# A change to a kernel

A Trainium2 kernel in raw Bass. Each change is traced through the code before it is run; then its result is given, and at the end why.

## The inputs

From the reference program:

~~~python
D_MODEL = 1024
BATCH = 1
SEQ = 128
DEPTH = 4
DEC_BATCH = 1
DEC_SEQ = 256
PAST_LEN = 128
GRID_W = 64
N_MIXERS = 3
N_ATTN_LAYERS = (DEPTH + 2) // 3
N_CONV_LAYERS = (DEPTH + 1) // 3
N_HGRN_LAYERS = DEPTH // 3
N_MOD = 9
N_NORMS = 6
D_FF = 2816
FFN_RES = 0.5
ATTN_HEADS = 16
ATTN_KV_HEADS = 4
ATTN_GROUPS = ATTN_HEADS // ATTN_KV_HEADS
HEAD_DIM = 64
ATTN_DIM = ATTN_HEADS * HEAD_DIM
WINDOW = 128
BLOCK = 128
ATTN_SCALE = HEAD_DIM ** -0.5
ROPE_BASE = 10000.0
ROPE_PAIRS_PER_AXIS = HEAD_DIM // 4
CONV_WIDTH = 3
HGRN_HEADS = 8
HGRN_DK = 128
HGRN_DV = D_MODEL // HGRN_HEADS
HGRN_FD = HGRN_HEADS * HGRN_DK
CHUNK = 16
EPS = 1e-6
kernel_name = 'hybrid_diffusion_prefix_trunk_step'
_drawn_inputs = setup_inputs
def setup_inputs(seed: int = 0) -> dict:
    key = jax.random.key(seed)
    ks = jax.random.split(key, 24)
    nrm = lambda k, shape, s: jax.random.normal(k, shape, jnp.float32) * s
    D = D_MODEL
    qkv_dim = ATTN_DIM + 2 * ATTN_KV_HEADS * HEAD_DIM
    return {
        'x_prompt': nrm(ks[0], (BATCH, SEQ, D), 1.0),
        'x_sample': nrm(ks[1], (DEC_BATCH, DEC_SEQ, D), 1.0),
        'cache_k': nrm(ks[2], (DEC_BATCH, N_ATTN_LAYERS, PAST_LEN, ATTN_KV_HEADS, HEAD_DIM), 1.0),
        'cache_v': nrm(ks[3], (DEC_BATCH, N_ATTN_LAYERS, PAST_LEN, ATTN_KV_HEADS, HEAD_DIM), 1.0),
        'state_hgrn': nrm(ks[4], (DEC_BATCH, N_HGRN_LAYERS, 2, HGRN_HEADS, HGRN_DK, HGRN_DV), 0.5),
        'c': nrm(ks[5], (DEC_BATCH, D), 1.0),
        'c_ctx': nrm(ks[6], (D,), 1.0),
        'w_ada': nrm(ks[7], (DEPTH, D, N_MOD * D), 0.5 * D ** -0.5),
        'b_ada': nrm(ks[8], (DEPTH, N_MOD * D), 0.01),
        'norm_g': 1.0 + nrm(ks[9], (DEPTH, N_NORMS, D), 0.05),
        'w_ffn_in': nrm(ks[10], (DEPTH, 2, D, 2 * D_FF), D ** -0.5),
        'w_ffn_out': nrm(ks[11], (DEPTH, 2, D_FF, D), D_FF ** -0.5),
        'w_attn_qkv': nrm(ks[12], (N_ATTN_LAYERS, D, qkv_dim), D ** -0.5),
        'w_attn_o': nrm(ks[13], (N_ATTN_LAYERS, ATTN_DIM, D), ATTN_DIM ** -0.5),
        'attn_sink': nrm(ks[14], (N_ATTN_LAYERS, ATTN_HEADS), 1.0),
        'w_conv_in': nrm(ks[15], (N_CONV_LAYERS, D, 3 * D), D ** -0.5),
        'conv_w': nrm(ks[16], (N_CONV_LAYERS, CONV_WIDTH, D), CONV_WIDTH ** -0.5),
        'conv_b': nrm(ks[17], (N_CONV_LAYERS, D), 0.01),
        'w_conv_out': nrm(ks[18], (N_CONV_LAYERS, D, D), D ** -0.5),
        'w_hgrn_in': nrm(ks[19], (N_HGRN_LAYERS, D, 3 * HGRN_FD + 2 * D), D ** -0.5),
        'hgrn_lb': nrm(ks[20], (2, DEPTH, HGRN_FD), 1.0),
        'hgrn_norm_g': 1.0 + nrm(ks[21], (N_HGRN_LAYERS, HGRN_DV), 0.05),
        'w_hgrn_out': nrm(ks[22], (N_HGRN_LAYERS, D, D), D ** -0.5),
    }
def setup_inputs(seed=0):
    import zlib
    import numpy as np
    out = dict(_drawn_inputs(seed))
    spreads = {}
    factors = {'state_hgrn': 8.0, 'attn_sink': 8.0, 'conv_b': 22.205, 'hgrn_norm_g': 17.066}
    for name, (base, spread) in spreads.items():
        noise = np.random.default_rng([zlib.crc32(name.encode()), seed]).standard_normal(out[name].shape)
        drawn = base * np.exp(spread * noise) if base else spread * noise
        out[name] = jnp.asarray(drawn.astype(out[name].dtype))
    for name, factor in factors.items():
        out[name] = (out[name] * factor).astype(out[name].dtype)
    return out
~~~

## The kernel

This version passes the check below. Parts that the changes do not touch are left out, as marked.

~~~python
from contextlib import ExitStack
import numpy as np
import concourse.bass as bass
from concourse import mybir
F32 = mybir.dt.float32
F32R = mybir.dt.float32r
I32 = mybir.dt.int32
ALU = mybir.AluOpType
ACT = mybir.ActivationFunctionType
AX_X = mybir.AxisListType.X
P = 128
D = 1024
# ... lines 13 to 15 left out
NT = T // P
# ... lines 17 to 81 left out
def build(nc, ins, outs, n_sub=12):
    W = ins
    sub_kind = ["ffn", "attn", "ffn", "ffn", "conv", "ffn", "ffn", "hgrn", "ffn", "ffn", "attn", "ffn"][:n_sub]
# ... lines 85 to 129 left out
    for s in range(N_SUB):
        mine, srcs = ffn_blocks(s) if sub_kind[s] == "ffn" else mixer_blocks(s)
# ... lines 132 to 146 left out
    def ffn_number(s):
        return sub_kind[:s].count("ffn")
# ... lines 149 to 165 left out
    for s in range(N_SUB):
        for u in range(*units_of[s]):
            if sub_kind[s] != "ffn":
# ... lines 169 to 265 left out
    h_lo_last, y_made, y_var_made, y_r_made, hn_made, hn_turned = (
        sem("h_lo_last"), sem("y_made"), sem("y_var_made"), sem("y_r_made"), sem("hn_made"), sem("hn_turned"))
    hf_low, hf_high = sem("hf_low"), sem("hf_high")
    h_low_made, h_high_made, h_lo_made = sem("h_low_made"), sem("h_high_made"), sem("h_lo_made")
# ... lines 270 to 728 left out
    def gp_attn(gp, s):
        G = nc.gpsimd
        a, mi = attn_number(s), mixer_number(s)
        def cosine(n):
            kind, i = ROPE_ORDER[n]
            gp.wait_ge(rope_rot, ROPE * a + n + 1)
            if kind == "k":
                gp.wait_ge(k_dup_copied, KVH * a + i + 1)
            G.tensor_tensor(rope_dst(n), rope_dst(n), cos_t, ALU.mult).then_inc(rope_cos, 1)
        def low_part(c):
            gp.wait_ge(mix_hi_made, DC * mi + c + 1)
            G.tensor_tensor(o_lo[:, c, :], tmp[:, 2 + c % 2, :], o_hi[:, c, :].bitcast(F32),
                            ALU.subtract).then_inc(o_lo_made, 1)
        gp.wait_ge(attn_in, 16 * 5 * (a + 1))
# ... lines 743 to 788 left out
    def gp_mix(gp, ph, i):
        G = nc.gpsimd
        if ph.kind == "conv_g":
            for j in range(4):
                c = 4 * i + j
                gp.wait_ge(mix_hi_made, DC * mixer_number(ph.s) + c + 1)
                G.tensor_tensor(o_lo[:, c, :], tmp[:, j, :], o_hi[:, c, :].bitcast(F32),
                                ALU.subtract).then_inc(o_lo_made, 1)
    def gp_core(gp, s):
        if sub_kind[s] == "hgrn":
            gp_hgrn_core(gp, s)
        elif sub_kind[s] == "attn":
            gp_attn(gp, s)
# ... lines 802 to 1207 left out
    def gp_hgrn_core(gp, s):
        G = nc.gpsimd
        mi = mixer_number(s)
        gp.wait_ge(mods_made, units_end[s])
        def decays(z, i, lv):
            h = 2 * i + z
            if lv == 0:
                need(gp, q_step[z], Q_STEPS * i)
                gp.wait_ge(scr_done[z], SCORE_STEPS * i + 1)
# ... lines 1217 to 1220 left out
            else:
                gp.wait_ge(t_step[z], T_STEPS * i + 1 + lv)
# ... lines 1223 to 1225 left out
        def level(z, i, lv):
            h = 2 * i + z
            if lv < LOW:
                gp.wait_ge(scr_done[z], SCORE_STEPS * i + 1)
                gp.wait_ge(woven_made[z], LOW * i + lv + 1)
            else:
                gp.wait_ge(scr_done[z], SCORE_STEPS * i + 2 + lv)
            need(gp, k_step[z], K_STEPS * i + 2 * lv)
            if lv > 0:
                gp.wait_ge(t_step[z], T_STEPS * i + 1 + lv)
# ... lines 1236 to 1238 left out
        def norm_root(z, i):
            gp.wait_ge(var_read[z], i + 1)
            G.tensor_tensor(hg_r[z][:, 4:4 + NT], hg_r[z][:, 0:NT], m_half, ALU.pow).then_inc(root_made[z], 1)
        def low_part(z, i):
            h = 2 * i + z
            gp.wait_ge(mix_hi_made, DC * mi + h + 1)
# ... lines 1245 to 1276 left out
    def _(sp):
# ... lines 1278 to 1307 left out
        def sub_layer(s):
            b0 = first_block[s]
            slabs = {}
            if sub_kind[s] == "ffn":
# ... lines 1312 to 1314 left out
            for b in range(n_blocks(s)):
                if s > 0 or b >= 4:
                    load_block(b0 + b)
                for u, k in slabs.get(b, ()):
                    if s > 0 and sub_kind[s - 1] == "attn":
                        sp.wait_ge(pv_done, DC * (attn_number(s - 1) + 1))
                    load_ada(u, k)
                if sub_kind[s] == "attn":
                    for u in range(*units_of[s]):
                        load_unit(s, u, b)
                if sub_kind[s] == "ffn":
                    if b == n_blocks(s) - 3:
                        write_gains(s)
                elif b == (3 if sub_kind[s] == "attn" else 12):
                    sp_core_start(sp, s)
                elif sub_kind[s] == "hgrn" and b % SLOTS == 4 and b > 2 * SLOTS:
                    i = b // SLOTS - 2
                    sp_hgrn_state_out(sp, i)
                    sp_hgrn_state_in(sp, i + 1)
            if sub_kind[s] != "ffn":
                write_gains(s)
            if sub_kind[s] == "attn":
                sp_core(sp, s)
                sp.wait_ge(prob_made, HEADS * (attn_number(s) + 1))
                sp.wait_ge(pt_done, HEADS * attn_number(s) + HEADS - 1)
            if sub_kind[s] == "hgrn":
                for z in range(2):
                    sp.wait_ge(scr_done[z], SCORE_STEPS * (PAIRS - 1) + 1 + LOW)
            read_gains(s)
            if sub_kind[s] == "hgrn":
                sp_core(sp, s)
        def first_slabs(ns):
            for n in ns:
                sp.dma_start(ada_first[n][:, :], ada_src(direct_units[n // DC], n % DC)).then_inc(ada_first_in[n], 16)
        first_slabs(range(3))
        sp.dma_start(base_k[:, :], ins["k_base"]).then_inc(consts_in, 16)
        for r0, nr, src in ((CW, 24, W["conv_w"].rearrange("l j (r p) -> (l j r) p", p=P)),
                            (CB, 8, W["conv_b"].rearrange("l (r p) -> (l r) p", p=P)),
                            (CC, 8, W["c"].rearrange("b (r p) -> (b r) p", p=P)),
                            (CX, 8, W["c_ctx"].rearrange("(r p) -> r p", p=P)),
                            (LB, 64, W["hgrn_lb"].rearrange("d l (r p) -> (d l r) p", p=P)),
                            (NG, 1, W["hgrn_norm_g"])):
            sp.dma_start(vin[r0:r0 + nr, 5, :], src).then_inc(vec_in, 16)
        first_slabs(range(3, 5))
        sp.dma_start(y[:, 0, :], W["x_prompt"][0]).then_inc(x_in, 16)
        sp.dma_start(y[:, 1:3, :], W["x_sample"][0].rearrange("(t p) d -> p t d", p=P)).then_inc(x_in, 16)
        first_slabs(range(5, 2 * DC))
        for b in range(4):
            load_block(b)
        for s in range(N_SUB):
            sub_layer(s)
        def store(dst, t):
            for n in range(2):
                sp.wait_ge(y_made, 2 * NT * (N_SUB - 1) + 2 * t + n + 1)
                sp.dma_start(dst[:, columns(n)], y[:, t, columns(n)]).then_inc(out_stored, 16)
        store(outs["y_prompt"][0], 0)
        for t in (1, 2):
            store(outs["y_sample"][0, (t - 1) * P:t * P, :], t)
        sp.wait_ge(out_stored, 16 * (2 * NT + stores_until(N_SUB)))
    @blk.tensor
    def _(pe):
        mm = nc.tensor.matmul
        def in_block(b, bank):
            pe.wait_ge(w_lo_made, b + 1)
            out = psum[bank][:, 0:T]
            for k in range(DC):
                wh = w_hi[:, b % RING, k * P:(k + 1) * P]
                wl = w_lo[:, b % RING, k * P:(k + 1) * P]
                mm(out, wh, h_hi[:, k, :], start=(k == 0), stop=False)
                mm(out, wh, h_lo[:, k, :], start=False, stop=False)
                last = mm(out, wl, h_hi[:, k, :], start=False, stop=(k == DC - 1))
            last.then_inc(block_done, 1)
        def first_blocks(s, banks):
            b0, n = first_block[s], 2 * NT * (s + 1)
            for pair in range(DC // 2):
                pe.wait_ge(h_low_made if pair < 2 else h_high_made, n - 1 + pair % 2)
                rest = slice(P, T)
                for j, bank in enumerate(banks):
                    if pair == 0:
                        pe.wait_ge(w_lo_made, b0 + j + 1)
                    for k in (2 * pair, 2 * pair + 1):
                        for w in (w_hi, w_lo):
                            mm(psum[bank][:, rest], w[:, (b0 + j) % RING, k * P:(k + 1) * P], h_hi[:, k, rest],
                               start=False, stop=False, skip_group_check=True)
            for half in (1, 0):
                pe.wait_ge(h_lo_made, (NT - 1) * (2 * (s + 1) - half))
                pe.wait_ge(h_lo_last, 2 * (s + 1) - half)
                for j, bank in enumerate(banks):
                    for k in range(4 * half, 4 * half + 4):
                        last = mm(psum[bank][:, 0:T], w_hi[:, (b0 + j) % RING, k * P:(k + 1) * P], h_lo[:, k, :],
                                  start=False, stop=(k == 3), skip_group_check=True)
                    if half == 0:
                        last.then_inc(block_done, 1)
        def first_tile(s, ks=range(DC)):
            b0 = first_block[s]
            places = [(k, j) for k in ks for j in range(2)]
            if s == 0:
                places = [(k, j) for j in range(2) for k in range(DC)]
            for k, j in places:
                pe.wait_ge(h_low_made if k < 4 else h_high_made, 2 * NT * s + 2)
                pe.wait_ge(w_lo_made, b0 + j + 1)
                for w in (w_hi, w_lo):
                    mm(psum[first_banks(s)[j]][:, 0:P], w[:, (b0 + j) % RING, k * P:(k + 1) * P], h_hi[:, k, 0:P],
                       start=(k == 0 and w is w_hi), stop=False, skip_group_check=True)
        def first_banks(s):
            return (6, 7) if sub_kind[s] == "ffn" else (0, 1)
        def out_half(b, t, n, hi, lo, opens, closes):
            out = psum[2 * t + n][:, :]
            mm(out, hi[:, tokens(t)], w_hi[:, b % RING, columns(n)], start=opens, stop=False)
            mm(out, hi[:, tokens(t)], w_lo[:, b % RING, columns(n)], start=False, stop=False)
            return mm(out, lo[:, tokens(t)], w_hi[:, b % RING, columns(n)], start=False, stop=closes)
        def moving_out(s, c):
            if sub_kind[s] == "ffn":
                return h2_hi[:, c % H2, :], h2_lo[:, c % H2, :]
            return o_hi[:, c, :], o_lo[:, c, :]
        def out_ready(s, c):
            if sub_kind[s] == "ffn":
                pe.wait_ge(h2_lo_made, FC * ffn_number(s) + c + 1)
            else:
                pe.wait_ge(o_lo_made, DC * mixer_number(s) + c + 1 + CREDIT)
        def out_block(s, c, b, tiles=range(NT)):
            pe.wait_ge(w_lo_made, b + 1)
            out_ready(s, c)
            hi, lo = moving_out(s, c)
            for t in tiles:
                for n in range(2):
                    last = out_half(b, t, n, hi, lo, c == 0, False)
            if t == NT - 1:
                last.then_inc(block_done, 1)
        def turn_normed(e, t, parts=range(2)):
            for half in parts:
                pe.wait_ge(hn_made, 2 * (NT * e + t) + half + 1)
                for k in range(4 * half, 4 * half + 4):
                    last = nc.tensor.transpose(psum[2 * t + half][:, k % 4 * P:(k % 4 + 1) * P],
                                               hn[:, t % 2, k * P:(k + 1) * P], ident)
                last.then_inc(hn_turned, 1)
        def out_tail(s, chunks, b):
            e = s + 1
            order = [(n, i) for n in range(2) for i in range(TAIL)]
            late_last = [(n, i) for n in range(2) for i in range(TAIL - 1)] + [(0, TAIL - 1), (1, TAIL - 1)]
            for t in range(NT):
                for n, i in late_last if t == 0 else order:
                    if t == 0 and n == 0:
                        pe.wait_ge(w_lo_made, b + i + 1)
                        out_ready(s, chunks[i])
                    hi, lo = moving_out(s, chunks[i])
                    last = out_half(b + i, t, n, hi, lo, False, i == TAIL - 1)
                    if t == NT - 1 and n == 1:
                        last.then_inc(block_done, 1)
                    elif i == TAIL - 1:
                        last.then_inc(acc_done, 1)
                    if t == NT - 1 and n == 0 and i == 0 and e < N_SUB:
                        turn_normed(e, 0, (0,) if sub_kind[e] == "ffn" else range(2))
            if e < N_SUB:
                if sub_kind[e] == "ffn":
                    turn_normed(e, 0, (1,))
                else:
                    turn_normed(e, 1)
                if sub_kind[s] == "ffn":
                    pe.wait_ge(a_read, FC * (ffn_number(s) + 1))
                    pe.wait_ge(b_read, FC * (ffn_number(s) + 1))
                    need(pe, mods_made, units_end[s])
                if sub_kind[e] == "ffn":
                    first_tile(e, (0,))
                    turn_normed(e, 1)
                    first_tile(e, (1, 2, 4, 5, 6, 3))
                    turn_normed(e, 2)
                    first_tile(e, (7,))
                else:
# ... lines 1484 to 1515 left out
        def ffn(s):
# ... lines 1517 to 1571 left out
        for half in range(4):
# ... lines 1573 to 1591 left out
        for s in range(N_SUB):
            if sub_kind[s] == "ffn":
                ffn(s)
# ... lines 1595 to 1597 left out
    def _(act):
# ... lines 1599 to 1608 left out
            need(act, ada_turned, turned_ahead(u))
            A(ada_rows[:, :], psum[bank][:, 0:ADA_COLS], ACT.Copy).then_inc(rows_copied, 1)
        def ffn(s):
            b0, n0 = first_block[s], FC * ffn_number(s)
            split_to = 6
            for f in range(FC):
                for b in range(split_to, at_a(f) + 6):
                    split(b0 + b)
                split_to = max(split_to, at_a(f) + 6)
                act.wait_ge(block_done, b0 + at_a(f) + 1)
                need(act, b_read, n0 + f - 1)
                A(tmp[:, f % 2, :], psum[6][:, 0:T], ACT.Silu).then_inc(a_read, 1)
                split(b0 + split_to)
                split_to += 1
            for b in range(split_to, n_blocks(s) + 2):
                split(b0 + b)
        def mixer(s):
            b0, n_in = first_block[s], in_blocks[s]
            if sub_kind[s] == "attn":
                load_table(ACT.Exp)
                act_attn(act, s, split, ada_copy)
            for ph in phases[s]:
                if ph.kind == "hgrn":
                    act_hgrn(act, s, split)
                if ph.kind in ("hgrn", "qkv"):
                    continue
                for i in range(ph.groups):
                    for half in range(2):
                        act_mix(act, ph, i, half)
                        p = ph.block0 - b0 + 4 * i + 2 * half
                        split(b0 + p + 6)
                        split(b0 + p + 7)
            for c in range(6, DC - TAIL + 6):
                split(b0 + n_in + c)
        def out_squares(e, t, n):
            s = e - 1
            if t < NT - 1 or n == 0:
                act.wait_ge(acc_done, acc_number(s, t, n))
            else:
                act.wait_ge(block_done, first_block[e])
            number = square_number(e, t, n, False)
            act.wait_ge(squares_made, number - 2)
            A(junk[number % 3], psum[2 * t + n][:, :], ACT.Square, scale=1.0 / 32,
              accum_out=o_ss[:, 2 * t + n:2 * t + n + 1]).then_inc(squares_made, 1)
        def y_squares(e, t):
            for n in range(2):
                if e == 0:
                    act.wait_ge(x_in, 32)
                else:
                    act.wait_ge(y_made, 2 * (NT * (e - 1) + t) + n + 1)
                number = square_number(e, t, n, True)
                need(act, squares_made, number - 2)
                A(junk[number % 3], y[:, t, columns(n)], ACT.Square, scale=1.0 / 32,
                  accum_out=y_ss[:, 2 * t + n:2 * t + n + 1]).then_inc(squares_made, 1)
        def modulate(e, t, half):
            act.wait_ge(hn_turned, 2 * (NT * e + t) + half + 1)
            act.wait_ge(s_ready, e + 1)
            act.wait_ge(mods_made, 3 * e + 2)
            if t == NT - 1 and half == 0:
                act.wait_ge(h_low_made, 2 * NT * (e + 1))
            g = group_of(t)
            for k in range(4 * half, 4 * half + 4):
                last = A(hf[:, t, k, :], psum[2 * t + half][:, k % 4 * P:(k % 4 + 1) * P], ACT.Identity,
                         bias=mod[:, 3 * e * DC + k, g:g + 1], scale=s_cols[:, k, g:g + 1])
            last.then_inc(hf_high if half else hf_low, 1)
        def load_table(function):
            A(small[:, 28:29], ones[:, 0:1], function)
        def boundary(e):
            if e > 0 and sub_kind[e - 1] in ("attn", "hgrn"):
                load_table(ACT.Silu)
            if e == N_SUB:
                for t in range(NT):
                    out_squares(e, t, 0)
                    out_squares(e, t, 1)
            elif e > 0:
                out_squares(e, 0, 0)
                out_squares(e, 0, 1)
                y_squares(e, 0)
                out_squares(e, 1, 0)
                out_squares(e, 1, 1)
# ... lines 1689 to 1698 stand in the diff
            else:
                y_squares(e, 0)
                ada_copy(2, 6)
                y_squares(e, 1)
                y_squares(e, 2)
                ada_copy(0, 6)
                for t in range(NT - 1):
                    modulate(e, t, 0)
                    modulate(e, t, 1)
                modulate(e, 2, 1)
                modulate(e, 2, 0)
            if e < N_SUB:
                for b in range(2, 6):
                    split(first_block[e] + b)
        def turn_copy(n, dst, src):
            act.wait_ge(turn_done, n + 1)
            A(dst, src, ACT.Copy).then_inc(turn_copied_a, 1)
        bias_rows = W["b_ada"].rearrange("l (r p) -> (l r) p", p=P)
        gain_rows = W["norm_g"].rearrange("l n (r p) -> (l n r) p", p=P)
        for n, (src, r0, nr) in enumerate(((bias_rows, 0, 128), (bias_rows, 128, 128), (bias_rows, 256, 32),
                                           (gain_rows, 0, 128), (gain_rows, 128, 64))):
            act.dma_start(vin[0:nr, n, :], src[r0:r0 + nr, :]).then_inc(vec_in, 16)
        for n, dst in ((1, b_cols[:, 128:256]), (3, g_cols[:, 0:128]), (5, misc[:, :])):
            turn_copy(n, dst, psum[n % 4][:, 0:VEC_ROWS[n]])
        act.wait_ge(turn_copied_a, 3)
        act.wait_ge(cond_made, 1)
        A(cond[:, :, 0], misc[:, CX:CX + DC], ACT.Silu).then_inc(cond_made, 1)
        A(cond[:, :, 1], misc[:, CC:CC + DC], ACT.Silu).then_inc(cond_made, 1)
        for s in range(N_SUB):
            boundary(s)
            if sub_kind[s] == "ffn":
                ffn(s)
            else:
                mixer(s)
        boundary(N_SUB)
    @blk.vector
    def _(dve):
        V = nc.vector
        def split(b):
            if b >= len(blocks):
                return
            dve.wait_ge(w_hi_made, b + 1)
            V.tensor_tensor(w_lo[:, b % RING, :], raw[:, b % RAW, :], w_hi[:, b % RING, :].bitcast(F32),
                            ALU.subtract).then_inc(w_lo_made, 1)
        def round_first(b):
            dve.wait_ge(raw_landed[b % RAW], 16 * (b // RAW + 1))
            V.tensor_copy(w_hi[:, b % RING, :], raw[:, b % RAW, :]).then_inc(w_hi_made, 1)
        def ada_add(half, bank):
            u = half // 2
            dve.wait_ge(ada_used, 2 * direct_units.index(u) + 2)
            dve.wait_ge(rows_copied, direct_units.index(u) + 1)
            V.tensor_tensor(ada_rows[:, :], psum[bank][:, 0:ADA_COLS], ada_rows[:, :], ALU.add).then_inc(rows_made, 1)
        def fold_slab(u, k):
            n = slab_number[u, k]
            dve.wait_ge(ada_landed[n % (DC // 2)], 16 * (n // (DC // 2) + 1))
            if k == 0:
                need(dve, sums_made, sum_number[u] - 1)
            for g in range(2):
                slab, c, acc = ada_raw[:, n % (DC // 2), :], cond[:, k, g:g + 1], fold[:, g, :]
                if k == 0:
                    V.tensor_scalar(acc, slab, c, None, ALU.mult).then_inc(fold_made, 1)
                else:
                    dve.wait_ge(fold_made, fold_number[u, k] - 3 + g)
                    V.scalar_tensor_tensor(out=acc, in0=slab, scalar=c, in1=acc, op0=ALU.mult,
                                           op1=ALU.add).then_inc(fold_made, 1)
        def fold_sum(u):
            dve.wait_ge(fold_made, fold_number[u, DC - 1])
            need(dve, ada_turned, u)
            V.tensor_reduce(fold_sums[:, :, :], fold[:, :, :].rearrange("p g (b i) -> p g b i", i=32), AX_X, ALU.add,
                            apply_transpose=True).then_inc(sums_made, 1)
        def mod_add(u, bank, at=0):
            dve.wait_ge(ada_turned, turned_ahead(u) + 1)
            bias = b_cols[:, mod_cols(u)].unsqueeze(2).to_broadcast([P, DC, 2])
            V.tensor_tensor(mod[:, mod_cols(u), :], psum[bank][:, at:at + 2 * DC].rearrange("p (c g) -> p c g", g=2),
                            bias, ALU.add).then_inc(mods_made, 1)
        def ffn(s):
            b0, n0 = first_block[s], FC * ffn_number(s)
            sums, folds = sums_of(s), folds_of(s)
            split_to = 6
            for f in range(FC):
# ... lines 1779 to 1805 left out
                if ph.kind in ("hgrn", "qkv"):
                    continue
                for i in range(ph.groups):
                    for half in range(2):
                        dve_mix(dve, ph, i, half)
                        p = ph.block0 - b0 + 4 * i + 2 * half
                        split(b0 + p + 6)
                        split(b0 + p + 7)
            for c in range(6, DC - TAIL + 6):
                split(b0 + n_in + c)
        def variance(ss, var, t, made):
            V.tensor_scalar(var[:, t:t + 1], ss[:, 2 * t:2 * t + 1], EPS, ss[:, 2 * t + 1:2 * t + 2], ALU.add,
                            ALU.add).then_inc(made, 1)
        def gated(e, t, n):
            s = e - 1
            dve.wait_ge(g_landed, 16 * e)
            dve.wait_ge(squares_made, square_number(e, t, n, False) + 1)
            V.tensor_tensor(og[:, t % 2, columns(n)], psum[2 * t + n][:, :], g_rows[:, group_of(t), columns(n)],
                            ALU.mult).then_inc(og_made, 1)
        def out_variance(e, t):
            dve.wait_ge(squares_made, square_number(e, t, 1, False) + 1)
            variance(o_ss, o_var_t, t, o_var_made)
        def residual(e, t):
            dve.wait_ge(og_made, 2 * (NT * (e - 1) + t) + 2)
            dve.wait_ge(o_r_made, NT * (e - 1) + t + 1)
            for n in range(2):
                V.scalar_tensor_tensor(out=y[:, t, columns(n)], in0=og[:, t % 2, columns(n)],
                                       scalar=o_r[:, t:t + 1], in1=y[:, t, columns(n)], op0=ALU.mult,
                                       op1=ALU.add).then_inc(y_made, 1)
        def y_variance(e, t):
            dve.wait_ge(squares_made, square_number(e, t, 1, True) + 1)
            variance(y_ss, y_var_t, t, y_var_made)
        def normed(e, t):
            dve.wait_ge(y_r_made, NT * e + t + 1)
            need(dve, y_made, 2 * (NT * (e - 1) + t) + 2 if e > 0 else 0)
            need(dve, hn_turned, 2 * (NT * e + t) - 2)
            for n in range(2):
                V.tensor_scalar(hn[:, t % 2, columns(n)], y[:, t, columns(n)], y_r[:, t:t + 1], None,
                                ALU.mult).then_inc(hn_made, 1)
        def hi_of(e, t, half):
            dve.wait_ge(hf_high if half else hf_low, NT * e + t + 1)
            ks = slice(4 * half, 4 * half + 4)
            V.tensor_copy(h_hi[:, ks, tokens(t)], hf[:, t, ks, :]).then_inc(h_high_made if half else h_low_made, 2)
        def hi_last(e, half):
            t, g = NT - 1, group_of(NT - 1)
            dve.wait_ge(hn_turned, 2 * (NT * e + t) + half + 1)
            dve.wait_ge(s_ready, e + 1)
            dve.wait_ge(mods_made, 3 * e + 2)
            if half == 1:
                dve.wait_ge(hf_high, NT * e + t + 1)
            for k in range(4 * half, 4 * half + 4):
                last = V.tensor_scalar(h_hi[:, k, tokens(t)], psum[2 * t + half][:, k % 4 * P:(k % 4 + 1) * P],
                                       s_cols[:, k, g:g + 1], mod[:, 3 * e * DC + k, g:g + 1], ALU.mult, ALU.add)
                if k % 2 == 1:
                    last.then_inc(h_high_made if half else h_low_made, 1)
        def lo_last(e, half):
            t, ks = NT - 1, slice(4 * half, 4 * half + 4)
            dve.wait_ge(hf_high if half else hf_low, NT * e + t + 1)
            dve.wait_ge(h_high_made if half else h_low_made, 2 * NT * (e + 1))
            V.tensor_tensor(h_lo[:, ks, tokens(t)], hf[:, t, ks, :], h_hi[:, ks, tokens(t)].bitcast(F32),
                            ALU.subtract).then_inc(h_lo_last, 1)
        def boundary(e):
            if e == 0:
                for t in range(NT):
                    y_variance(e, t)
                for t in range(NT):
                    normed(e, t)
                for u in (1, 0):
                    ada_add(2 * u + 1, 6)
                    mod_add(u, 7)
                round_first(0)
                split(0)
                hi_of(e, 0, 0)
                round_first(1)
                hi_of(e, 0, 1)
                split(1)
                hi_of(e, 1, 0)
                hi_last(e, 0)
                hi_of(e, 1, 1)
                hi_last(e, 1)
# ... lines 1886 to 1891 stand in the diff
                residual(e, 0)
                y_variance(e, 0)
                normed(e, 0)
                gated(e, 1, 0)
                out_variance(e, 1)
                gated(e, 1, 1)
                residual(e, 1)
                hi_of(e, 0, 0)
# ... lines 1900 to 1914 stand in the diff
            else:
                for t in range(NT):
                    gated(e, t, 0)
                    out_variance(e, t)
                    gated(e, t, 1)
                    residual(e, t)
            if e < N_SUB:
                for b in range(2, 6):
                    split(first_block[e] + b)
        def turn_copy(n, dst, src):
            dve.wait_ge(turn_done, n + 1)
            V.tensor_copy(dst, src).then_inc(turn_copied_v, 1)
        V.memset(cond[:, :, :], 0.0).then_inc(cond_made, 1)
        V.memset(ones[:, :], 1.0).then_inc(consts_set, 1)
        V.memset(m_half, -0.5).then_inc(consts_set, 1)
        for x in range(4):
            dve.sem_inc(bank_free[x], 1)
        for n, dst in ((0, b_cols[:, 0:128]), (2, b_cols[:, 256:288]), (4, g_cols[:, 128:192])):
            turn_copy(n, dst, psum[n % 4][:, 0:VEC_ROWS[n]])
        dve.wait_ge(turn_copied_v, 2)
        dve.wait_ge(turn_copied_a, 1)
        for s in range(N_SUB):
            boundary(s)
            if sub_kind[s] == "ffn":
                ffn(s)
            else:
                mixer(s)
        boundary(N_SUB)
    @blk.gpsimd
    def _(gp):
        G = nc.gpsimd
        cols_n = [0]
        def scale_gains(s):
            gp.wait_ge(mods_made, 3 * s + 2 if s > 0 else 1)
            for signal, n in ((h_low_made, 2 * NT * s), (h_high_made, 2 * NT * s), (hf_low, NT * s), (hf_high, NT * s)):
                need(gp, signal, n)
            g = g_cols[:, norm_col(s, 0):norm_col(s, 0) + DC].unsqueeze(2).to_broadcast([P, DC, 2])
            n = cols_n[0] = cols_n[0] + 1
            G.tensor_tensor(s_cols[:, :, :], mod[:, mod_cols(3 * s + 1), :], g, ALU.mult).then_inc(cols_step, 1)
            gp.wait_ge(cols_step, n)
            G.tensor_tensor(s_cols[:, :, :], s_cols[:, :, :], g, ALU.add).then_inc(s_ready, 1)
        def out_gains(s):
            gp.wait_ge(mods_made, 3 * s + 3)
            need(gp, g_written, 16 * s)
            g = g_cols[:, norm_col(s, 1):norm_col(s, 1) + DC].unsqueeze(1).to_broadcast([P, 2, DC])
            m = mod[:, mod_cols(3 * s + 2), :].rearrange("p c g -> p g c")
            if s % 3 == 1:
                G.tensor_tensor(g_out[:, :, :], m, g, ALU.mult).then_inc(g_ready, 1)
                return
            n = cols_n[0] = cols_n[0] + 1
            G.tensor_tensor(g_out[:, :, :], m, g, ALU.mult).then_inc(cols_step, 1)
            gp.wait_ge(cols_step, n)
            G.tensor_scalar(g_out[:, :, :], g_out[:, :, :], 0.5, None, ALU.mult).then_inc(g_ready, 1)
        def gains(s):
            out_gains(s)
            if s + 1 < N_SUB:
                scale_gains(s + 1)
        def out_root(e, t):
            gp.wait_ge(o_var_made, NT * (e - 1) + t + 1)
            G.tensor_tensor(o_r[:, t:t + 1], o_var_t[:, t:t + 1], m_half[:, 0:1], ALU.pow).then_inc(o_r_made, 1)
        def y_root(e, t):
            gp.wait_ge(y_var_made, NT * e + t + 1)
            G.tensor_tensor(y_r[:, t:t + 1], y_var_t[:, t:t + 1], m_half[:, 0:1], ALU.pow).then_inc(y_r_made, 1)
        def lo_half(e, t, half):
            gp.wait_ge(h_high_made if half else h_low_made, 2 * (NT * e + t) + 2)
            ks = slice(4 * half, 4 * half + 4)
            G.tensor_tensor(h_lo[:, ks, tokens(t)], hf[:, t, ks, :], h_hi[:, ks, tokens(t)].bitcast(F32),
                            ALU.subtract).then_inc(h_lo_made, 1)
        def boundary(e):
            if e == 0:
                for t in range(NT):
                    y_root(e, t)
                scale_gains(0)
                for half in (1, 0):
                    for t in range(NT - 1):
                        lo_half(e, t, half)
            elif e < N_SUB:
# ... lines 1992 to 2001 stand in the diff
        def ffn(s):
            n0 = FC * ffn_number(s)
            for f in range(FC):
                if f == FC - TAIL:
                    gains(s)
                gp.wait_ge(h2_hi_made, n0 + f + 1)
                G.tensor_tensor(h2_lo[:, f % H2, :], tmp[:, 2 + f % 2, :], h2_hi[:, f % H2, :].bitcast(F32),
                                ALU.subtract).then_inc(h2_lo_made, 1)
        def mixer(s):
            for ph in phases[s]:
                if ph.kind == "conv_g":
                    gains(s)
                for i in range(ph.groups):
                    gp_mix(gp, ph, i)
            if sub_kind[s] == "hgrn":
                gains(s)
            elif sub_kind[s] == "attn":
                out_gains(s)
            gp_core(gp, s)
            if sub_kind[s] == "attn":
                scale_gains(s + 1)
        gp.sem_inc(o_lo_made, CREDIT)
        gp.wait_ge(turn_copied_a, 2)
        gp.wait_ge(turn_copied_v, 3)
        gp.wait_ge(consts_set, 2)
        for s in range(N_SUB):
            boundary(s)
            if sub_kind[s] == "ffn":
                ffn(s)
            else:
                mixer(s)
        boundary(N_SUB)
    block_ctx.__exit__(None, None, None)
    sem_stack.close()
    psum_stack.close()
INPUTS = ["x_prompt", "x_sample", "cache_k", "cache_v", "state_hgrn", "c", "c_ctx", "w_ada", "b_ada", "norm_g",
          "w_ffn_in", "w_ffn_out", "w_attn_qkv", "w_attn_o", "attn_sink", "w_conv_in", "conv_w", "conv_b",
          "w_conv_out", "w_hgrn_in", "hgrn_lb", "hgrn_norm_g", "w_hgrn_out"]
OUTPUTS = [("y_prompt", (1, TP, D)), ("y_sample", (1, TS, D)), ("new_k", (1, 2, TP, KVH, HD)),
           ("new_v", (1, 2, TP, KVH, HD)), ("new_state", (1, 1, 2, HG, P, P))]
def kernel(**inputs):
    import concourse.bacc as bacc
    from concourse.bass_utils import run_bass_kernel_spmd
    nc = bacc.Bacc("TRN2", target_bir_lowering=False, num_devices=1)
    arrays = {name: np.ascontiguousarray(inputs[name]) for name in INPUTS}
    arrays.update(host_constants())
    ins = {name: nc.dram_tensor(name, a.shape, mybir.dt.from_np(a.dtype), kind="ExternalInput").ap()
           for name, a in arrays.items()}
    outs = {name: nc.dram_tensor(name, shape, F32, kind="ExternalOutput").ap() for name, shape in OUTPUTS}
    build(nc, ins, outs)
    results = run_bass_kernel_spmd(nc, [arrays], core_ids=[0]).results[0]
    return tuple(results[name] for name, _ in OUTPUTS)
~~~

## The check

Each version is built for the chip and then run in the instruction-level simulator with its race detector on. The run must end, and the outputs must be finite and agree with the reference within bounds. A version can fail by a data race, a semaphore race, a deadlock, NaN or inf, wrong values, a read of memory that it has not written, or a refusal by the build. The simulator fills memory that was never written with NaN and refuses most reads of bytes that still belong to an earlier tile. The race detector takes semaphore waits and drains, with what follows from them, as order. Queue order serves between TensorE's matmuls and transposes, except in the row-tile case below; on another engine it does not order a compute instruction's write after an earlier compute instruction's read, whatever the distance. It also counts as data races, when nothing orders them, two engines on one PSUM bank and 32-partition quadrant, reads included; two matmuls from different row tiles of one tiling mode into one bank and quadrant; and two Pool instructions in which different Q7 cores both read or both write the same 16 partitions, the cores being counted from each operand's start partition. A wait on an engine's compute instruction covers its earlier compute instructions. Most reads of SBUF or PSUM bytes last written under another tensor's name are refused, padding included.

## Change 1, to the kernel above

~~~diff
--- before.py
+++ after.py
@@ -1689,10 +1689,16 @@
                 modulate(e, 0, 0)
                 y_squares(e, 1)
                 out_squares(e, 2, 0)
-                out_squares(e, 2, 1)
-                modulate(e, 0, 1)
-                y_squares(e, 2)
-                modulate(e, 1, 0)
+                if sub_kind[e] == "ffn":
+                    out_squares(e, 2, 1)
+                    modulate(e, 0, 1)
+                    y_squares(e, 2)
+                    modulate(e, 1, 0)
+                else:
+                    modulate(e, 0, 1)
+                    out_squares(e, 2, 1)
+                    modulate(e, 1, 0)
+                    y_squares(e, 2)
                 modulate(e, 1, 1)
                 modulate(e, 2, 1)
                 modulate(e, 2, 0)
@@ -1886,6 +1892,7 @@
                 lo_last(e, 1)
                 lo_last(e, 0)
             elif e < N_SUB:
+                ahead = sub_kind[e] != "ffn"
                 gated(e, 0, 0)
                 out_variance(e, 0)
                 gated(e, 0, 1)
@@ -1900,15 +1907,24 @@
                 y_variance(e, 1)
                 normed(e, 1)
                 gated(e, 2, 0)
+                if ahead:
+                    hi_of(e, 0, 1)
                 out_variance(e, 2)
                 gated(e, 2, 1)
                 residual(e, 2)
-                hi_of(e, 0, 1)
+                if ahead:
+                    hi_of(e, 1, 0)
+                else:
+                    hi_of(e, 0, 1)
                 y_variance(e, 2)
                 normed(e, 2)
-                hi_of(e, 1, 0)
-                hi_last(e, 0)
-                hi_of(e, 1, 1)
+                if ahead:
+                    hi_of(e, 1, 1)
+                    hi_last(e, 0)
+                else:
+                    hi_of(e, 1, 0)
+                    hi_last(e, 0)
+                    hi_of(e, 1, 1)
                 hi_last(e, 1)
                 lo_last(e, 1)
                 lo_last(e, 0)
@@ -1992,10 +2008,16 @@
                 for t in range(NT):
                     out_root(e, t)
                     y_root(e, t)
-                gp.wait_ge(h_high_made, 2 * (NT * e + NT - 2) + 2)
-                for half in (1, 0):
+                if sub_kind[e] == "ffn":
+                    gp.wait_ge(hn_made, 2 * NT * (e + 1))
                     for t in range(NT - 1):
-                        lo_half(e, t, half)
+                        for half in (1, 0):
+                            lo_half(e, t, half)
+                else:
+                    gp.wait_ge(h_high_made, 2 * (NT * e + NT - 2) + 2)
+                    for half in (1, 0):
+                        for t in range(NT - 1):
+                            lo_half(e, t, half)
             else:
                 for t in range(NT):
                     out_root(e, t)
~~~

### Trace

**Step 1. The hunks.**
- ACT `boundary(e)`, 0 < e < N_SUB: for mixers, `modulate(e, 0, 1)` moves ahead of `out_squares(e, 2, 1)`, and `modulate(e, 1, 0)` ahead of `y_squares(e, 2)`. Touches `hf`, banks 1, 2 and 5, `hf_low`, `hf_high`, `squares_made`. The ffn order is kept.
- DVE `boundary(e)`: defines `ahead`, true for mixers.
- DVE again: with `ahead`, `hi_of(e, 0, 1)` follows `gated(e, 2, 0)`, `hi_of(e, 1, 0)` follows `residual(e, 2)`, and `hi_of(e, 1, 1)` precedes `hi_last(e, 0)`. Touches `h_hi`, `h_low_made`, `h_high_made`. The ffn order is kept.
- Pool `boundary(e)`: for ffn, a wait on `hn_made` replaces the wait on `h_high_made`, and the loops become t outer, half inner. Touches `h_lo` and `h_lo_made`. The mixer arm keeps the old text.

**Step 2. ACT, mixer arm: do the square numbers still match?** The squares run y(1), o(2,0), o(2,1), y(2) in both arms. Only `modulate` calls slide between them, and those do not increment `squares_made`. `square_number` is left out, but the sequence it numbers is unchanged, as are the `junk` slots it selects.

**Step 3. Can the mixer interleaving deadlock?** Take e = 1.
- `modulate(1, 0, 1)` waits `hn_turned >= 2*3 + 2 = 8`. For a mixer, PE calls `turn_normed(e, 0, range(2))` inside the tail at t = 2, n = 0, i = 0. That needs `hn_made` 8 from `normed(1, 0)`, which DVE issues well before `gated(1, 2, 0)`.
- PE can then go on to finish bank 5, so `out_squares(1, 2, 1)` gets its `block_done`.
- DVE `hi_of(1, 0, 1)` waits `hf_high >= 4`, given by that modulate. `gated(1, 2, 0)` before it needs only the square of bank 4, issued earlier on ACT.
- `hi_of(1, 1, 0)` waits `hf_low >= 5`, from `modulate(1, 1, 0)`, which needs `hn_turned` 9. PE turns tile 1 right after the tail, and `normed(1, 1)` is already issued. The ACT work before it needs only PE's tail.
- `y_squares(1, 2)` waits for `y_made` from `residual(1, 2)`, which DVE issues before `hi_of(1, 1, 0)`. `y_variance(1, 2)` comes later. No cycle appears. The turn of tile 2 for a mixer is in left-out lines.

**Step 4. Do the mixer's counts keep their meaning?** `h_low_made` still rises for tile 0, tile 1, then the last tile's two increments; `h_high_made` does likewise. Moving `hi_of(e, 1, 1)` ahead of `hi_last(e, 0)` changes neither sequence alone. `modulate(e, 2, 0)` still waits `h_low_made >= 2 * NT * (e + 1)`, so ACT reads bank 4 only after `hi_last(e, 0)`. `hi_last(e, 1)` waits `hf_high`, which separates its bank 5 reads from `modulate(e, 2, 1)`. `hi_last(e, 0)` on bank 4 can overlap ACT only on bank 5. That is a different bank, hence clean under the Trainium skill's PSUM page.

**Step 5. The new Pool wait: is it reachable?** For ffn e = 2, `hn_made >= 2*3*3 = 18` is the last half of `normed(2, 2)`. DVE needs `y_r_made` for tile 2, and Pool issued `y_root(e, 2)` before this wait. The other needs are PE turns of earlier tiles. Closed by the order of `y_root(e, t)` before the wait. Dropping the `h_high_made` wait exposes no read, since each `lo_half` waits on its own half: `2 * (NT * e + t) + 2`. Every operand is SBUF and was already used by Pool.

**Step 6. Who consumes `h_lo_made`, and does the count still name the same bytes?** PE `first_blocks(s, banks)`:
`for half in (1, 0): pe.wait_ge(h_lo_made, (NT - 1) * (2 * (s + 1) - half))`, then `pe.wait_ge(h_lo_last, 2 * (s + 1) - half)`, then matmuls moving `h_lo[:, k, :]` for k in `4 * half .. 4 * half + 3`, over all T = 384 columns.
NT = 3 gives four Pool increments per boundary. For s = 2:
- Start of boundary: `h_lo_made` = 8.
- half = 1: wait for 2*(6 - 1) = 10.
- half = 0: wait for 12.

Old Pool order: (half 1, t 0) to 9, (half 1, t 1) to 10, (half 0, t 0) to 11, (half 0, t 1) to 12. At 10, the upper halves of both tiles are done, matching k = 4..7.
New ffn order: (t 0, half 1) to 9, (t 0, half 0) to 10, (t 1, half 1) to 11, (t 1, half 0) to 12. At 10, `h_lo[:, 4:8, tokens(1)]` is still to be written.

**Step 7. Does another wait order that write before the PE read?**
- `h_lo_last >= 5` comes from DVE `lo_last(2, 1)`, which waits `hf_high` from ACT and `h_high_made` from DVE itself. No edge from Pool's third `lo_half` leads there.
- The earlier PE waits in `first_blocks` are on `h_low_made`, `h_high_made` and `w_lo_made`. The first two come from DVE; the split incrementing the third subtracts `w_hi` from `raw` and waits only `w_hi_made`.
- Pool's third operation increments `h_lo_made` only to 11. The next PE wait that includes it is the 12 of half = 0, after the k = 4..7 matmuls are issued.

So PE's moving read of columns 128..255 at k = 4..7 and Pool's write of the same bytes are unordered. A late write would also feed stale low parts.

**Step 8. Does the ffn path use `first_blocks`?** The call lies in left-out lines. `first_banks(s)` gives `(6, 7)` for ffn, and `out_tail` calls `first_tile(e, ...)` for ffn, which opens these banks with only columns 0:P and `stop=False`, covering only h_hi products. The printed function that completes such an opening, with the rest columns and h_lo, is `first_blocks`, and it is the only printed reader waiting on `h_lo_made`. Sub-layer 0 is unaffected, since `e == 0` keeps half outer. The first affected boundary is e = 2, after the attention layer; e = 3 and the later ffn boundaries repeat it.

**Step 9. Mixer Pool arm.** It keeps half outer, so a count of 4s + 2 means both upper halves. Increments per boundary stay four, so later thresholds do not drift.

**Step 10. Weighing.** The mixer reordering holds in every printed wait. The ffn Pool loop changes which writes a shared count stands for, while the PE threshold stays tile-complete by half. The forecast is a data race on `h_lo` between a Pool write and a TensorE read at the first ffn boundary after the start. Wrong values could follow from the same fault, but the missing order exists on every schedule. No deadlock or refusal is expected. The residual doubt is the left-out call in PE `ffn(s)`.

Verdict before the run: it fails with a data race (chance of passing: 4 in 100).

### Result

The version failed with a data race.

~~~text
RaceCondition: Single-core race (core 0)
READ(h_lo_51) without proper synchronization with prior op WRITE(h_lo_51) which is Pool instruction #83, but this READ is only synchronized with Pool instructions through #82.
Prior Instruction I-32618 :  PL TensorTensor wait:S[h_high_made]>=16 out=[dt.float32r@h_lo_51_set+1664:[[3072, 128], [384, 4], [1, 128]]] in=[dt.float32@hf_61_set+1536:[[3072, 128], [1, 512]], dt.float32@h_hi_50_set+1664:[[3072, 128], [384, 4], [1, 128]]] op=AluOpType.subtract  update:S[h_lo_made]++1
Current Instruction I-5297 :  PE Matmult wait:S[h_lo_last]>=5 out=[dt.float32@bank6_set:[[512, 128], [1, 384]]] in=[dt.float32r@h_lo_51_set+1536:[[3072, 128], [1, 384]], dt.float32r@w_hi_53_set+2560:[[6144, 128], [1, 128]]] start_tensor_calc=False stop_tensor_calc=False tile_size=(128, 128) tile_position=(0, 0) 
~~~

## Trying a fix

Steps 6 and 7 found it. The message's Pool write waits `h_high_made` >= 16 (e = 2, t = 1, upper half); the PE read waits `h_lo_last` >= 5 and starts at k = 4. Tile-outer order completes both upper halves at 11, so the PE threshold must count that.

~~~diff
--- before.py
+++ after.py
@@ -1398,5 +1398,5 @@
                                start=False, stop=False, skip_group_check=True)
             for half in (1, 0):
-                pe.wait_ge(h_lo_made, (NT - 1) * (2 * (s + 1) - half))
+                pe.wait_ge(h_lo_made, 2 * (NT - 1) * (s + 1) - half)
                 pe.wait_ge(h_lo_last, 2 * (s + 1) - half)
                 for j, bank in enumerate(banks):
~~~

For s = 2 the waits become 11 and 12. At 11 the upper halves of tiles 0 and 1 are written, and the fourth write touches only k below 4. Half-outer boundaries reach the same count after one extra write, so the wait is merely stricter there. Pool's writes need only DVE signals, not these matmuls, so no cycle is expected. A left-out reader counting `h_lo_made`, or a hidden race from the new mixer order, remains the risk. Chance of passing: 89 in 100.

The patched version passed the check.

The run confirms that a threshold of 11 at `s` = 2 closes the race and that no other fault shows; the patched version was not run on a chip. The patch cures the fault and keeps the tile-outer loops. At boundary 0 half stays outer, so wherever PE comes through `first_blocks` it now waits for 3 where 2 would do. The mixer boundaries also keep half outer, and there too the new threshold counts one write more than the upper halves need. The calls of `first_blocks` are in left-out lines. A condition on the kind of boundary would keep the old threshold at both. The mixer hunks were not tested alone.

## Why change 1 failed

The deciding rule is the check's: a read of bytes that another engine wrote must be ordered after that write, and a wait on an engine's compute instruction covers its earlier compute instructions, not its later ones. Before the change, half was the outer loop, so PE's threshold came with the last upper-half write. The Trainium skill's overview page ("The Big Picture") calls unsynchronized access by independent engines a real hazard. A chip could multiply by the preceding sub-layer's low parts (not run).

The trace in hindsight. The forecast was right, and by the real cause. Steps 6 and 7 decided it.

Step 3 has two false clauses. "needs only the square of bank 4": `gated` also waits `g_landed` for 16. "The ACT work before it needs only PE's tail": `y_squares(1, 1)` waits `y_made` from DVE's `residual(1, 1)`, and `modulate` waits `s_ready` and `mods_made`. Neither changes the finding.

Step 5's "The other needs are PE turns of earlier tiles" is also incomplete: `normed(2, 2)` needs `y_made` from `residual(2, 2)` as well, and before it DVE must pass `hi_of(2, 0, 1)` and `y_variance(2, 2)`, which wait for `hf_high` and `squares_made` from ACT. None of these waits on a `lo_half` of boundary 2, so the new Pool wait is still reachable.

Step 8 rested on a left-out call of `first_blocks`. The message's PE matmul, with its wait on `h_lo_last`, settles it. The pass of the patched version is consistent with the mixer reordering being sound.

To carry over. When a producer's loops over halves and tiles are swapped under one shared counting semaphore, write out which bytes each count stands for and compare that with every consumer's threshold, even if the total per round is unchanged.
